# A change to a kernel

A Trainium2 kernel in Tile. Each change is traced through the code before it is run; then its result is given, and at the end why.

## The inputs

From the reference program:

~~~python
D_MODEL = 1024
BATCH = 1
SEQ = 256
DEPTH = 1
W_MIX = 1024
N_BRANCH = 3
W_A = W_MIX
H_A = 4
DH_A = W_A // H_A
MLSTM_CHUNK = 64
QK_CONV = 4
W_B = W_MIX
CONF_K = 31
W_C = W_MIX
H_C = 8
DH_C = W_C // H_C
G_C = 2
HPG_C = H_C // G_C
KV_W = G_C * DH_C
CMP_LEN = 32
CMP_STRIDE = 16
CMP_HIDDEN = 256
SLC_LEN = 64
N_SLC = 16
WINDOW = 512
NSA_QBLOCK = 64
NEG = -1e30
IN_SPLITS = (W_A, W_A, W_A, W_A, W_A, H_A, H_A,
             W_B, W_B, W_B,
             W_C, KV_W, KV_W, KV_W, KV_W, KV_W, KV_W, 3 * H_C, W_C,
             N_BRANCH * D_MODEL)
N_IN = sum(IN_SPLITS)
F_GATE_OFFSET = 5 * W_A + H_A
kernel_name = 'hybrid_mlstm_conformer_nsa_trunk'
_first_inputs = setup_inputs
_narrow_inputs = setup_inputs
~~~

The reference program's inputs, by name, type and shape:

~~~text
x: float32 [1, 256, 1024]
c: float32 [1, 1024]
w_ada: float32 [1, 1024, 3072]
b_ada: float32 [1, 3072]
norm_pre: float32 [1, 1024]
norm_post: float32 [1, 1024]
w_in: float32 [1, 1024, 14880]
b_in: float32 [1, 14880]
mlstm_conv_w: float32 [1, 4, 2048]
mlstm_conv_b: float32 [1, 2048]
mlstm_norm: float32 [1, 1024]
conf_dw_w: float32 [1, 31, 1024]
conf_dw_b: float32 [1, 1024]
conf_ln_g: float32 [1, 1024]
conf_ln_b: float32 [1, 1024]
nsa_cmp_pe: float32 [1, 2, 32, 128]
nsa_cmp_w1: float32 [1, 2, 4096, 256]
nsa_cmp_w2: float32 [1, 2, 256, 128]
w_branch: float32 [1, 3, 1024, 1024]
w_out: float32 [1, 1024, 1024]
~~~

## The kernel

This version passes the check below. Parts that the changes do not touch are left out, as marked.

~~~python
import collections
from contextlib import ExitStack
import numpy as np
import concourse.bass as bass
import concourse.tile as tile
from concourse import mybir
from concourse._compat import with_exitstack
from concourse.masks import make_identity
F32 = mybir.dt.float32
F32R = mybir.dt.float32r
AF = mybir.ActivationFunctionType
OP = mybir.AluOpType
AX = mybir.AxisListType
S = 256
D = 1024
KT = D // 128
H_A = 4
H_C = 8
CONF_K = 31
QK_CONV = 4
N_ADA = 3 * D
SIZES = dict(aq=1024, ak=1024, av=1024, ao=1024, az=1024, ai=4, af=4, ba=1024, bb=1024, bz=1024,
             cq=1024, ckc=256, cvc=256, cks=256, cvs=256, ckw=256, cvw=256, cg=24, cz=1024, mg=3072)
OFF = {}
_o = 0
for _n, _s in SIZES.items():
    OFF[_n] = _o
    _o += _s
N_IN = _o
VROW = ("av", "cv", "mg")
COLS = dict(av=("av",), cv=("cvs", "cvw"), mg=("mg",))
ORDER = [(n, 0) for n in ("ckc", "cvc", "cks", "ckw")] + [("cv", 0), ("cv", 1)] + [("cq", i) for i in range(4)]
for _i in range(H_A):
    ORDER += [("aq", _i), ("ak", _i)]
    if _i % 2 == 0:
        ORDER += [("av", _i), ("av", _i + 1)]
    ORDER += [("az", _i), ("bz", _i)]
ORDER += [(n, i) for n in ("ao", "cz", "mg") for i in range(SIZES[n] // 256)]
GROUP = {ng: i for i, ng in enumerate(ORDER)}
AI, AFG, CG, N_MISC = 0, 4, 8, 32
VB_MG = 1024 + 512 + N_MISC
PAR = {}
_c = 0
for _n, _s in (("c", 8), ("b_ada", 24), ("npre", 8), ("b_ba", 8), ("b_bb", 8), ("npost", 8),
               ("b_in", 2 * len(ORDER)), ("qkw", QK_CONV * 16), ("qkb", 16), ("anorm", 8), ("cw", CONF_K * 8), ("cb", 8),
               ("lng", 8), ("lnb", 8), ("pe", 64), ("w2", 512)):
    PAR[_n] = _c
    _c += _s
NPAR = _c
NEARLY = 56
CATCH = 7
BRANCHES = ((2, "c"), (0, "a"), (1, "b"))
AHEAD = {2: ((0, 1), ()), 0: ((0,), (1,)), 1: ((0, 1), ())}
HEAT = (5, 3, 6)
LEAD = 2
BANKS = dict(mm=3, sd=3, ml=2)
BIG, MID = 10, 3
RAWS, HIS, LOS = 4, 3, 3
GAP = 600.0
SLACK = 250.0
BACKLOG = 1500.0
ROOM = dict(act=900.0, dve=900.0)
class Loom:
    HOP = {"pe": 250.0, "act": 130.0, "dve": 150.0, "dma": 0.0}
    OWN = {"pe": 0.0, "act": 140.0, "dve": 125.0, "dma": 0.0}
    def __init__(self, pin):
        self.pin = pin
        self.free = dict(pe=0.0, act=0.0, dve=0.0, dma=1750.0)
        self.due = {}
        self.last = {}
        self.floor = {}
        self.turn = {}
        self.rings = {}
        self.table = None
        self.window, self.busy, self.cold = 0, 0.0, False
        self.tasks = []
        self.fill = []
        self.forcing = 0
        self.run = False
    def alloc(self, tile, tag, bufs):
        ring = self.rings.setdefault(tag, dict(free=[0.0] * bufs, live=collections.deque()))
        if not ring["free"]:
            old = ring["live"].popleft()
            ring["free"].append(self.last.get(old, 0.0))
        self.floor[tile.tensor.name] = min(ring["free"])
        ring["free"].remove(min(ring["free"]))
        ring["live"].append(tile.tensor.name)
        return tile
    def drop(self, *tiles):
        for t in tiles:
            for ring in self.rings.values():
                if t.tensor.name in ring["live"]:
                    ring["live"].remove(t.tensor.name)
                    ring["free"].append(self.last.get(t.tensor.name, 0.0))
    def slot(self, tag, n=1):
        while tag in self.rings and len(self.rings[tag]["free"]) < n and not self.forcing:
            yield self.now() + 300
        if tag in self.rings and len(self.rings[tag]["free"]) >= n:
            yield sorted(self.rings[tag]["free"])[n - 1] + self.HOP["pe"]
    @staticmethod
    def span(ap):
        return ap.offset, ap.offset + sum(n_ * abs(s_) - abs(s_) for s_, n_ in list(ap.ap)[1:]) + 1
    def when(self, engine, ap):
        known = self.due.get(ap.tensor.name)
        if not known:
            return 0.0
        lo, hi = self.span(ap)
        t = 0.0
        for (a, b), (end, by) in known.items():
            if a < hi and lo < b:
                t = max(t, end + (self.HOP if by != engine else self.OWN)[engine])
        return t
    def until(self, engine, *aps):
        return max(self.when(engine, a) for a in aps) + (SLACK if engine == "pe" else 0.0)
# ... lines 115 to 134 left out
    def clocked(self, start, cost):
        w = int(start // 3413)
        while self.window < w:
            self.cold = self.busy < (0.9 if self.cold else 0.5) * 3413
            self.busy = 0.0
            self.window += 1
        self.busy += cost * (2 if self.cold else 1)
        return cost * (2 if self.cold else 1)
    @staticmethod
    def width(a):
        return int(np.prod(a.shape[1:]))
    def issue(self, engine, op, fn, args, kw):
# ... lines 147 to 173 left out
        return inst
    def load(self, queue, dst, src):
        self.pin(queue.dma_start(dst, src))
        bytes_ = 128 * 4 * self.width(dst) if dst.shape[0] == 128 else 0
        start = max(self.free["dma"], self.floor.get(dst.tensor.name, 0.0) + 1270)
        self.free["dma"] = end = self.done("dma", start, bytes_ / 400, [dst], [])
        self.due[dst.tensor.name][self.span(dst)] = (end + 900, "dma")
    def room(self, engine):
        return self.free[engine] - ROOM[engine]
    def now(self):
        return self.free["pe"]
    def weave(self):
        while True:
            full = self.free["dve"] > self.now() + BACKLOG
            task = next((t for t in self.tasks if t[0] <= self.now() and not (full and t[3] == 3)), None)
            if task is None:
                break
            self.step(task)
        while self.fill and self.free["dve"] < self.now() + GAP:
            self.step(self.fill[0])
            if self.fill[0][2]:
                self.fill.pop(0)
    def step(self, task):
        try:
            task[0] = next(task[1])
        except StopIteration:
            task[2] = True
            if task in self.tasks:
                self.tasks.remove(task)
    def spawn(self, gen, rank=2):
        task = [0.0, gen, False, rank]
        i = next((i for i, t in enumerate(self.tasks) if t[3] > rank or (t[3] == rank == 1)), len(self.tasks))
        self.tasks.insert(i, task)
        return task
    def need(self, task):
        self.forcing += 1
        while not task[2]:
            self.step(task)
        self.forcing -= 1
    def calm(self, engine, ap):
        yield self.until(engine, ap)
        while self.run and not self.forcing:
            yield self.now() + 300
    def after(self, *tasks):
        for t in tasks:
            while not t[2]:
                if self.forcing:
                    self.need(t)
                else:
                    yield self.now() + 300
class Line:
    def __init__(self, loom, engine, name):
        self.loom, self.engine, self.name = loom, engine, name
    def __getattr__(self, op):
        fn = getattr(self.engine, op)
        return lambda *args, **kw: self.loom.issue(self.name, op, fn, args, kw)
@with_exitstack
def trunk(ctx: ExitStack, tc, xtok, wada, wave0, wgrp, wmisc, w1, wbr, wout, par, vbias, out):
    nc = tc.nc
    const = ctx.enter_context(tc.tile_pool(name="const", bufs=1))
    mid = ctx.enter_context(tc.tile_pool(name="mid", bufs=MID))
    vrow = ctx.enter_context(tc.tile_pool(name="vrow", bufs=2))
    raws = ctx.enter_context(tc.tile_pool(name="raws", bufs=RAWS))
    his = ctx.enter_context(tc.tile_pool(name="his", bufs=HIS))
    los = ctx.enter_context(tc.tile_pool(name="los", bufs=LOS))
    big = ctx.enter_context(tc.tile_pool(name="big", bufs=BIG))
    work = ctx.enter_context(tc.tile_pool(name="work", bufs=2))
    dram = ctx.enter_context(tc.tile_pool(name="dram", bufs=1, space=bass.MemoryType.DRAM))
    psum = ctx.enter_context(tc.tile_pool(name="psum", bufs=4, space=bass.MemoryType.PSUM))
    loom = Loom(tc.keep_in_program_order)
    act, dve, pe = [Line(loom, e, n) for e, n in ((nc.scalar, "act"), (nc.vector, "dve"), (nc.tensor, "pe"))]
    pool = nc.gpsimd
    until, weave, spawn, need, drop = loom.until, loom.weave, loom.spawn, loom.need, loom.drop
    def bigt(name, dt=F32, shape=None):
        return big.tile(shape or [128, KT, S], dt, name=name, tag="big")
    def midt(name, shape):
        return mid.tile(shape, F32, name=name, tag="mid")
    def vbt(name):
        return vrow.tile([128, D], F32, name=name, tag="vb")
    def bank(name, kind="mm"):
        return loom.alloc(psum.tile([128, 512], F32, name=name, tag=kind, bufs=BANKS[kind]), kind, BANKS[kind])
    def ringt(pool_, shape, name, tag, bufs, dt=F32):
        return loom.alloc(pool_.tile(shape, dt, name=name, tag=tag, bufs=bufs), tag, bufs)
    def rawt(shape, name):
        return ringt(raws, shape, name, "raw", RAWS)
    def mm(o, l, r, start, stop, **kw):
        return pe.matmul(o, l, r, start=start, stop=stop, **kw)
    def flip(o, a):
        return pe.transpose(o, a, ident)
    ones = const.tile([128, 128], F32, name="ones")
    pool.memset(ones, 1.0)
    eps = const.tile([128, 1], F32, name="eps")
    pool.memset(eps, 1e-6)
    warm = const.tile([128, 1], F32, name="warm")
    def heat(n):
        ps = bank("ps_heat")
        for _ in range(n):
            mm(ps[:, 0:128], ones, ones, True, True)
        drop(ps)
    x_sb = bigt("x_sb", shape=[128, 2, D])
    p_sb = const.tile([128, NPAR], F32, name="p_sb")
    loom.load(nc.scalar, p_sb[:, 0:NEARLY], par[:, 0:NEARLY])
    for t in range(2):
        loom.load(nc.sync, x_sb[:, t], xtok[:, D * t:D * t + D])
    heat(HEAT[0])
    act.activation(warm, ones[:, 0:1], AF.Sqrt)
    def pc(name, i=0, n=1):
        return p_sb[:, PAR[name] + i:PAR[name] + i + n]
    ident = const.tile([128, 128], F32, name="ident")
    make_identity(nc, ident)
    cb = const.tile([128, D], F32, name="cb")
    ps_cb = [bank("ps_cb", "sd") for _ in range(2)]
    for i in range(2):
        for j in range(4):
            mm(ps_cb[i][:, 128 * j:128 * j + 128], pc("c", 4 * i + j).broadcast_to([128, 128]), ident, True, True)
        dve.tensor_copy(cb[:, 512 * i:512 * i + 512], ps_cb[i])
        drop(ps_cb[i])
    def causal(o, rows_ge_cols, fill):
        pool.affine_select(out=o, in_=o, compare_op=OP.is_ge, fill=fill, base=0,
                           pattern=[[-1, 128]] if rows_ge_cols else [[1, 128]],
                           channel_multiplier=1 if rows_ge_cols else -1)
    upper = const.tile([128, 128], F32, name="upper")
    pool.memset(upper, 1.0)
    causal(upper, False, 0.0)
    m_dec = const.tile([128, S], F32, name="m_dec")
    pool.memset(m_dec, 0.0)
    causal(m_dec[:, 0:128], False, 1e30)
    msk0 = const.tile([128, 272], F32, name="msk0")
    msk1 = const.tile([128, 528], F32, name="msk1")
    pool.memset(msk0, 0.0)
    pool.memset(msk1, 0.0)
    for m in (msk0[:, 0:128], msk0[:, 128:256], msk1[:, 0:128], msk1[:, 400:528]):
        causal(m, True, -1e30)
    keep = const.tile([128, 2, 16], F32, name="keep")
    pool.memset(keep, 1.0)
    for m, b, f in ((msk0[:, 256:272], 0, -1e30), (msk1[:, 384:400], 1, -1e30),
                    (keep[:, 0], 0, 0.0), (keep[:, 1], 1, 0.0)):
        pool.affine_select(out=m, in_=m, compare_op=OP.is_ge, fill=f, base=128 * b - 31,
                           pattern=[[-16, 16]], channel_multiplier=1)
    def split(raw, hi, lo):
        yield until("act", raw)
        act.copy(hi, raw)
        yield until("dve", hi)
        dve.tensor_tensor(lo, raw, hi, op=OP.subtract)
    order = []
    for n, i in ORDER:
        if n != "mg":
            order.append(("wgrp", (GROUP[n, i],), 2, 1))
    vb_mg = {}
    def load_vb(b):
        vb_mg[b] = vbt("vb_mg")
        loom.load(nc.sync, vb_mg[b], vbias[:, VB_MG + D * b:VB_MG + D * b + D].broadcast_to([128, D]))
    for b, _ in BRANCHES:
        order.append(lambda b=b: load_vb(b))
        for c in range(2):
            order += [("wgrp", (GROUP["mg", 4 * b + 2 * q + i],), 2, 1) for q in AHEAD[b][c] for i in range(2)]
            order += [("wbr", (b, 2 * c + i), 2, 1) for i in range(2)]
    order += [("wout", (p,), 2, 1) for p in range(4)]
    vb_kv = const.tile([128, 512 + N_MISC], F32, name="vb_kv")
    wm = work.tile([128, KT * N_MISC], F32, name="wm", tag="mv_")
    vb_av = vbt("vb_av")
    order.insert(1, lambda: loom.load(nc.sync, p_sb[:, NEARLY:], par[:, NEARLY:]))
    order.insert(2, lambda: loom.load(nc.sync, wm, wmisc))
    order.insert(4, lambda: loom.load(nc.sync, vb_kv, vbias[:, 1024:VB_MG].broadcast_to([128, 512 + N_MISC])))
    order.insert(9, lambda: loom.load(nc.sync, vb_av, vbias[:, 0:1024].broadcast_to([128, D])))
    arrays = dict(wgrp=wgrp, wbr=wbr, wout=wout)
    loads = collections.deque(order)
    halves = collections.deque()
    ready = collections.deque()
    held = [0, 0]
    def prefetch():
        while loads and held[0] + held[1] < RAWS:
            entry = loads.popleft()
            if callable(entry):
# ... lines 348 to 351 left out
            src = arrays[a][i] if i else arrays[a]
            loom.load(nc.sync, raw, src)
            held[0] += 1
            for h in range(n):
                halves.append(((a,) + i, raw[:, 1024 * h:1024 * h + 1024], h == n - 1))
    def stage():
        prefetch()
        for entry in list(ready):
            if not halves:
                need(entry[3])
        key, raw, last = halves.popleft()
        hi = ringt(his, [128, 1024], "w_hi", "hi", HIS, F32R)
        lo = ringt(los, [128, 1024], "w_lo", "lo", LOS, F32R)
        def work_():
            yield from split(raw, hi, lo)
            if last:
                drop(raw)
                held[0] -= 1
                prefetch()
        ready.append((key, hi, lo, spawn(work_(), 0)))
    def part(name, *i):
        while (loads or halves) and len(ready) < 1 + LEAD:
            stage()
        key, hi, lo, task = ready.popleft()
        assert key == (name,) + i, (key, name, i)
        need(task)
        return hi, lo
    def rsqrt(v, r, t):
        dve.reciprocal(r, v)
        act.activation(r, r, AF.Sqrt)
        yield until("dve", r)
        dve.tensor_tensor(t, r, v, op=OP.mult)
        dve.scalar_tensor_tensor(t, t, -0.5, r, op0=OP.mult, op1=OP.mult)
        dve.scalar_tensor_tensor(r, t, 1.5, r, op0=OP.add, op1=OP.mult)
    def at_once(gen):
        for _ in gen:
            pass
    xn = bigt("xn")
    xnf = xn.rearrange("p k s -> p (k s)")
    ptr = [bank("ps_x", kind) for kind in ("mm", "sd", "ml", "ml")]
    ss, r, v = [work.tile([128, 2], F32, name=f"x{n}", bufs=1) for n in "srv"]
    rrow = const.tile([128, S], F32, name="rrow")
    def evac_x(i):
        dve.tensor_tensor(xn[:, 2 * i:2 * i + 2], ptr[i].rearrange("p (k s) -> p k s", k=2),
                          rrow[:, None, :].broadcast_to([128, 2, S]), op=OP.mult)
        drop(ptr[i])
    for t in range(2):
        act.activation(xnf[:, D * t:D * t + D], x_sb[:, t], AF.Square, accum_out=ss[:, t:t + 1])
        for k in range(KT):
            flip(ptr[k // 2][:, 256 * (k % 2) + 128 * t:256 * (k % 2) + 128 * t + 128],
                 x_sb[:, t, 128 * k:128 * k + 128])
    act.activation(r, ss, AF.Sqrt, bias=eps, scale=1.0 / D)
    heat(HEAT[1])
    def x_norm():
        dve.reciprocal(r, r)
        dve.tensor_tensor(v, v, r, op=OP.mult)
        dve.tensor_tensor(v, v, r, op=OP.mult)
        dve.scalar_tensor_tensor(r, v, -3.0, r, op0=OP.add, op1=OP.mult)
        ps = bank("ps_rx")
        for t in range(2):
            mm(ps[:, 128 * t:128 * t + 128], r[:, t:t + 1].broadcast_to([128, 128]), ident, True, True)
        act.mul(rrow, ps[:, 0:S], -0.5)
        drop(ps)
    adac = const.tile([128, 24], F32, name="adac")
    def ada_dot(row, j):
        return dve.scalar_tensor_tensor(row, row, 1.0, cb, op0=OP.mult, op1=OP.mult, accum_out=adac[:, j:j + 1])
# ... lines 418 to 420 left out
    acol = const.tile([128, 8], F32, name="acol")
    bcol = const.tile([128, 8], F32, name="bcol")
# ... lines 423 to 425 left out
        raw = rawt([128, 2, D], "a_raw")
# ... lines 427 to 469 left out
        def w0(f, j, w, x, start, stop):
            c = (f % 4) * 256 + j * 128
            mm(banks[f][:, j * S:(j + 1) * S], w[f // 4][:, c:c + 128], x[:, k], start, stop, skip_group_check=True)
# ... lines 473 to 481 left out
    gather4 = const.tile([128, 32], F32, name="gather4")
# ... lines 483 to 486 left out
    def u_gen():
        for f in range(8):
            sg = ringt(work, [128, S], "sg", "t256", 2)
            act.activation(sg, banks[f][:, S:2 * S], AF.Sigmoid, bias=pc("b_bb", f))
            yield until("dve", sg) if f > 2 else 0.0
            dve.scalar_tensor_tensor(u[:, f, 1:], banks[f][:, 0:S], pc("b_ba", f), sg, op0=OP.add, op1=OP.mult)
            drop(banks[f], sg)
            if f > 2:
                yield loom.now()
# ... lines 496 to 504 left out
    def feat(o, hi, lo, x_hi, x_lo):
        for k in range(KT):
            w = hi[:, k * 128:k * 128 + 128]
            mm(o, w, x_hi[:, k], k == 0, False)
            mm(o, w, x_lo[:, k], False, False)
            if k % 2 == 1:
                weave()
        for k in range(KT):
            mm(o, lo[:, k * 128:k * 128 + 128], x_hi[:, k], False, k == KT - 1)
            if k % 4 == 3:
                weave()
    def group_feat(name, i, evac):
        g = GROUP[name, i]
        for j in range(2):
            hi, lo = part("wgrp", g)
            ps = bank("ps_f")
            feat(ps[:, 0:S], hi, lo, h_hi, h_lo)
            evac(2 * i + j, ps[:, 0:S], pc("b_in", 2 * g + j))
    def tok(source, x_hi, x_lo, evac):
        pss = [bank("ps_t") for _ in range(2)]
        for h in range(4):
            hi, lo = part(*source(h // 2))
            for t in range(2):
# ... lines 528 to 537 left out
                if h == 3:
                    evac(t, ps)
    def group_tok(name, c, evac):
        tok(lambda i: ("wgrp", GROUP[name, 2 * c + i]), h_hi, h_lo, evac)
    def evac_fn(dst, fn=AF.Identity):
        def f(t, ps, b):
            act.activation(dst(t), ps, fn, bias=b)
        return f
# ... lines 546 to 560 left out
    def conv_gen():
        for f in range(0, 8, 2):
            if f == 2:
                need(g_u)
            yield from dwconv([u[:, f], u[:, f + 1]], lambda e: u[:, f + e, 1:], CONF_K,
                              lambda j, e: pc("cw", j * 8 + f + e), lambda e: pc("cb", f + e), "acc")
    def fold(a):
        dve.tensor_tensor(a[:, 0:2], a[:, 0:2], a[:, 2:4], op=OP.add)
        dve.tensor_tensor(a[:, 0], a[:, 0], a[:, 1], op=OP.add)
    def lnorm_gen():
# ... lines 571 to 575 left out
        ps = bank("ps_mu", "sd")
# ... lines 577 to 594 left out
        ps = bank("ps_rc", "sd")
        for t in range(2):
            mm(ps[:, t:t + 1], a[:, 0, 128 * t:128 * t + 128], ones[:, 0:1], True, True)
        v, r, n = [work.tile([128, 2], F32, name=f"rc{i}", bufs=1) for i in range(3)]
# ... lines 599 to 604 left out
        ps = bank("ps_rc", "sd")
# ... lines 606 to 612 left out
        for h in range(2):
            c = u[:, 4 * h:4 * h + 4, 1:]
            dve.tensor_tensor(c, c, r[:, None, :].broadcast_to([128, 4, S]), op=OP.mult)
    def conf_tail(y_hi, y_lo):
        for h in range(2):
            yield until("act", u[:, 4 * h + 3, 1:])
            for k in range(4 * h, 4 * h + 4):
                act.activation(u[:, k, 1:], u[:, k, 1:], AF.Silu, bias=pc("lnb", k), scale=pc("lng", k))
            for k in range(4 * h, 4 * h + 4, 2):
                yield until("dve", u[:, k + 1, 1:])
                dve.tensor_tensor(zb[:, k:k + 2], zb[:, k:k + 2], u[:, k:k + 2, 1:], op=OP.mult)
                yield from ysplit(zb, y_hi, y_lo, k)
    def ysplit(y, y_hi, y_lo, k):
        yield until("act", y[:, k:k + 2])
        act.copy(y_hi[:, k:k + 2], y[:, k:k + 2])
        yield until("dve", y_hi[:, k:k + 2])
        dve.tensor_tensor(y_lo[:, k:k + 2], y[:, k:k + 2], y_hi[:, k:k + 2], op=OP.subtract)
    def raw_slot():
        held[1] += 1
        while held[0] + held[1] > RAWS:
            yield loom.now() + 300
    def raw_free(raw):
        drop(raw)
        held[1] -= 1
        prefetch()
    def gate_gen():
# ... lines 639 to 647 left out
        gp = const.tile([128, 8], F32, name="gp")
# ... lines 649 to 652 left out
        ps = bank("ps_g", "sd")
        flip(ps[0:8, 0:128], gp)
        grow = const.tile([8, 128], F32, name="grow")
# ... lines 656 to 658 left out
        scratch = dram.tile([8, 128], F32, name="scratch")
# ... lines 660 to 663 left out
    kk = [const.tile([128, 528], F32, name=f"kk{g}") for g in range(2)]
    vtok = midt("vtok", [128, 2, 2, 256])
    vcmp = [const.tile([128, 128], F32, name=f"vcmp{g}") for g in range(2)]
    for g in range(2):
        pool.memset(vcmp[g], 0.0)
    def cmp_gen(j):
# ... lines 670 to 675 left out
        ps = bank("ps_c1", "sd")
        def load(c):
            w = rawt([128, 8, 256], "w1_raw")
            loom.load(nc.sync, w, w1[4 * j + c])
            return w
# ... lines 681 to 698 left out
        ps = bank("ps_c2", "sd")
        for f in range(2):
            mm(ps[:, 32 * f:32 * f + 32], part[:, 128 * f:128 * f + 128], gather4, True, True)
        hid = work.tile([128, 64], F32, name="hid", tag="hid")
# ... lines 703 to 706 left out
        t = work.tile([128, 64], F32, name="gt", tag="gt")
# ... lines 708 to 711 left out
        act.activation(t, t, AF.Tanh, scale=0.7978845608028654)
# ... lines 713 to 737 left out
    def cmp_both():
        yield from cmp_gen(1)
        yield from cmp_gen(0)
    tokm = const.tile([128, 2, N_MISC], F32, name="tokm")
    gsig = const.tile([128, 2, 24], F32, name="gsig")
    acols = const.tile([128, 2, 4], F32, name="acols")
    thr = const.tile([128, 2, 4], F32, name="thr")
    mrow = const.tile([128, S], F32, name="mrow")
    pool.memset(mrow, 0.0)
    mspread = midt("mspread", [128, 4 * S])
    def misc_gen():
        yield until("pe", wm)
        yield from loom.slot("ml")
        ps = bank("ps_m", "ml")
# ... lines 752 to 761 left out
        ps = bank("ps_m", "ml")
# ... lines 763 to 773 left out
        def small(name):
            return work.tile([128, 2, 4], F32, name=name, tag=name, bufs=1)
# ... lines 776 to 797 left out
        ps = bank("ps_b", "ml")
# ... lines 799 to 808 left out
        ps = bank("ps_r", "ml")
# ... lines 810 to 822 left out
        scratch = dram.tile([4, S], F32, name="mscr")
# ... lines 824 to 826 left out
        ps = bank("ps_mt", "ml")
# ... lines 828 to 834 left out
        act.activation(thr, thr, AF.Exp, scale=-1.0)
        yield loom.now() + 4000
        loom.load(nc.sync, mspread, scratch.rearrange("h s -> (h s)")[None, :].broadcast_to([128, 4 * S]))
    SC = 128.0 ** -0.5
    def nsa_gen(qs, oc, ptc):
        for g in range(2):
            for t in range(2):
                pm = bigt("pm", shape=[128, 4, 528])
                mx = work.tile([128, 3, 4], F32, name="mx", tag="mx")
                def two(ap):
                    w = ap[:, 256:384]
                    return bass.AP(tensor=w.tensor, offset=w.offset, ap=[list(w.ap[0]), [144, 2], [1, 128]])
                def segments(ap):
                    if t == 0:
                        return [ap[:, 256:272], ap[:, 0:128], ap[:, 128:256]]
                    return [ap[:, 384:400], ap[:, 0:256], two(ap)]
                segs = [[], [], []]
                msk = segments(msk1 if t else msk0)
                def score(j):
                    q = qs[:, 4 * g + j, 128 * t:128 * t + 128]
                    ps = bank("ps_s", "sd")
                    if t == 0:
                        mm(ps[:, 0:272], q, kk[g][:, 128:400], True, True)
                        return segments(ps)
                    mm(ps[:, 0:256], q, kk[g][:, 0:256], True, True)
                    ps2 = bank("ps_s", "sd")
                    mm(ps2[:, 0:272], q, kk[g][:, 256:528], True, True)
                    w = ps2[:, 0:128]
                    return [ps2[:, 128:144], ps[:, 0:256],
                            bass.AP(tensor=w.tensor, offset=w.offset, ap=[list(w.ap[0]), [144, 2], [1, 128]])]
# ... lines 865 to 882 left out
                sm = work.tile([128, 3, 4], F32, name="sm", tag="sm")
# ... lines 884 to 905 left out
                for i in range(3):
                    z = sm[:, i, :, None] if len(full[i].shape) == 3 else sm[:, i, :, None, None]
                    dve.tensor_tensor(full[i], full[i], z.broadcast_to(list(full[i].shape)), op=OP.mult)
                    yield loom.room("dve")
                yield until("pe", pm)
# ... lines 911 to 916 left out
                def flips(c, kind, kt):
                    w = 16 if kind == 2 else 128
                    yield from loom.slot("sd")
                    pt = bank("ps_p", "sd")
                    for j in range(4):
                        flip(pt[0:w, 128 * j:128 * j + 128], pm[:, j, c:c + w])
                    yield until("act", pt)
                    if kind == 2:
                        act.copy(ptc[0:16, :], pt[0:16, :])
                        drop(pt)
                        return vcmp[g], ptc
                    p_t = ringt(work, [128, 512], "p_t", "p_t", 2)
                    act.copy(p_t, pt)
                    drop(pt)
                    return vtok[:, kt, kind, 128 * g:128 * g + 128], p_t
                ops = yield from flips(*blocks[0])
                for b in range(len(blocks)):
                    v, p_t = ops
                    if b + 1 < len(blocks):
                        ops = yield from flips(*blocks[b + 1])
                    yield until("pe", p_t)
                    mm(po, v, p_t, b == 0, b == len(blocks) - 1)
                yield until("act", po)
                act.copy(oc[:, 4 * g:4 * g + 4, 128 * t:128 * t + 128], po.rearrange("p (j q) -> p j q", j=4))
                drop(po)
    def qk_gen(pre, dst, e0, *deps):
        yield from loom.after(*deps)
        yield until("act", pre)
        yield from dwconv([pre[:, 0], pre[:, 1]], lambda e: dst[:, e], QK_CONV,
                          lambda j, e: pc("qkw", 16 * j + e0 + e), lambda e: pc("qkb", e0 + e), "qacc")
        drop(pre)
        yield from loom.calm("act", dst)
        act.activation(dst, dst, AF.Silu)
    st = work.tile([128, 4, 2, 6], F32, name="st", tag="st", bufs=1)
    mv = work.tile([128, 4, 2, 2], F32, name="mv", tag="mv", bufs=1)
    dab = work.tile([128, 4, 2], F32, name="dab", tag="dab", bufs=1)
    def weigh_gen(h, mq, mk, w, *deps):
        yield from loom.after(*deps)
        yield until("pe", mq, mk)
        yield from loom.slot("ml")
        ps = bank("ps_qk", "ml")
# ... lines 958 to 963 left out
        dve.scalar_tensor_tensor(w[:, 0:256], pb[:, 0:256], acols[:, 0, h:h + 1], m_dec,
                                 op0=OP.subtract, op1=OP.add)
        dve.scalar_tensor_tensor(w[:, 256:384], pb[:, 128:256], acols[:, 1, h:h + 1], m_dec[:, 0:128],
                                 op0=OP.subtract, op1=OP.add)
        yield until("act", w)
        act.activation(w, w, AF.Exp, scale=-1.0)
        yield until("dve", w)
        dve.scalar_tensor_tensor(w, ps[:, 0:384], 1.0 / 16, w, op0=OP.mult, op1=OP.mult)
        drop(ps)
    def head_gen(h, w, v, num, *deps):
        yield from loom.after(*deps)
        yield until("pe", w, v)
        for t in range(2):
            yield from loom.slot("ml")
            pn = bank("ps_n", "ml")
            for s in range(t + 1):
                c = 128 * t if s == 0 else 256
                mm(pn[:, 0:257], w[:, c:c + 128], v[:, s], s == 0, s == t)
            yield until("act", pn)
            act.activation(dab[:, h, t:t + 1], pn[:, 256:257], AF.Abs)
            act.copy(num[:, 2 * h + t], pn[:, 0:256])
            drop(pn)
            yield until("dve", num[:, 2 * h + t])
            dve.bn_stats(st[:, h, t], num[:, 2 * h + t])
            dve.bn_aggr(mv[:, h, t], st[:, h, t])
    def hnorm_gen(num, ga):
        f = work.tile([128, 4, 2], F32, name="hf_", tag="hf_", bufs=1)
        v2 = work.tile([128, 4, 2], F32, name="hv_", tag="hv_", bufs=1)
        dve.tensor_tensor(f, dab, thr.rearrange("p t h -> p h t"), op=OP.max)
        dve.reciprocal(f, f)
        dve.tensor_tensor(v2, f, f, op=OP.mult)
        dve.tensor_tensor(v2, v2, mv[:, :, :, 1], op=OP.mult)
        dve.tensor_scalar(v2, v2, 1e-5, None, op0=OP.add)
        v3 = work.tile([128, 4, 2], F32, name="hw_", tag="hw_", bufs=1)
        v4 = work.tile([128, 4, 2], F32, name="hx_", tag="hx_", bufs=1)
        yield from rsqrt(v2, v3, v4)
        dve.tensor_tensor(f, f, v3, op=OP.mult)
        for h in range(4):
            for t in range(2):
                hn = num[:, 2 * h + t]
                dve.tensor_scalar(hn, hn, mv[:, h, t, 0:1], f[:, h, t:t + 1], op0=OP.subtract, op1=OP.mult)
            yield until("pe", num)
            yield from loom.slot("ml")
            pt = bank("ps_ht", "ml")
            for t in range(2):
                for i in range(2):
                    flip(pt[:, 256 * i + 128 * t:256 * i + 128 * t + 128], num[:, 2 * h + t, 128 * i:128 * i + 128])
            gg = ga[:, 2 * h:2 * h + 2]
            yield until("dve", pt)
            dve.tensor_tensor(gg, pt.rearrange("p (i q) -> p i q", i=2), gg, op=OP.mult)
            drop(pt)
    g_conv = [0.0, conv_gen(), False]
    loom.fill.append(g_conv)
    for j, n in enumerate(("ckc", "cvc")):
        group_feat(n, 0, evac_fn(lambda t, j=j: ckv[:, j, t]))
    g_cmp = spawn(cmp_both())
    g_misc = spawn(misc_gen())
    def evac_kk(slc):
        o = (128, 0) if slc else (256, 400)
        def f(t, ps, b):
            for i in range(2):
                act.activation(kk[t][:, o[i]:o[i] + 128], ps[:, 128 * i:128 * i + 128], AF.Identity, bias=b)
        return f
    for n, ev in (("cks", evac_kk(True)), ("ckw", evac_kk(False))):
        group_feat(n, 0, ev)
    group_tok("cv", 0, lambda t, ps: dve.tensor_tensor(vtok[:, t].rearrange("p a b -> p (a b)"), ps, vb_kv[:, 0:512],
                                                       op=OP.add))
    qs = bigt("qs")
    for i in range(4):
        group_feat("cq", i, evac_fn(lambda t: qs[:, t]))
    oc = bigt("oc")
    ptc = const.tile([128, 512], F32, name="ptc")
    pool.memset(ptc, 0.0)
    def nsa_all():
        yield from loom.after(g_cmp, g_misc)
        yield until("pe", *kk)
        yield from nsa_gen(qs, oc, ptc)
    g_nsa = spawn(nsa_all())
    g_head, g_w = [], []
    def silu_gen(h, *deps):
        yield from loom.after(*deps)
        for z in (ga, zb):
            if h < 3:
                yield from loom.calm("act", z[:, 2 * h:2 * h + 2])
            act.activation(z[:, 2 * h:2 * h + 2], z[:, 2 * h:2 * h + 2], AF.Silu)
    g_silu = []
    num = bigt("num")
    ga = bigt("ga")
    zb = bigt("zb")
    for h in range(4):
        qk = work.tile([128, 4, S], F32, name="qk")
        deps = g_head[-1:]
        for e0, n in ((0, "aq"), (8, "ak")):
            pre = ringt(work, [128, 2, 1 + S], "pre", "pre", 2)
            pool.memset(pre[:, :, 0:1], 0.0)
            group_feat(n, h, evac_fn(lambda t: pre[:, t % 2, 1:]))
            deps.append(spawn(qk_gen(pre, qk[:, e0 // 4:e0 // 4 + 2], e0 + 2 * h, *deps[-1:]), 1))
        if h:
            g_silu.append(spawn(silu_gen(h - 1, deps[-1]), 1))
        w = work.tile([128, 384], F32, name="wt", tag="wt", bufs=1)
        g_w.append(spawn(weigh_gen(h, qk[:, 0:2], qk[:, 2:4], w, *deps), 1))
        if h % 2 == 0:
            v2 = work.tile([128, 2, 2, 257], F32, name="mv_")
            pool.memset(v2[:, :, :, 256:257], 1.0)
            def evac_av(t, ps):
                dve.tensor_tensor(v2[:, :, t, 0:256], ps.rearrange("p (a b) -> p a b", a=2),
                                  vb_av[:, 256 * h:256 * h + 512].rearrange("p (a b) -> p a b", a=2), op=OP.add)
            group_tok("av", h // 2, evac_av)
        g_head.append(spawn(head_gen(h, w, v2[:, h % 2], num, g_w[-1]), 1))
        group_feat("az", h, evac_fn(lambda t: ga[:, t]))
        group_feat("bz", h, evac_fn(lambda t: zb[:, t]))
        for t in deps:
            need(t)
    g_silu.append(spawn(silu_gen(3, g_w[-1]), 1))
    def gated(t, s, y, scale=None):
        if y is ga:
            yield from loom.after(*g_silu)
        yield until("dve", s)
        if scale is None:
            dve.tensor_tensor(y[:, t], y[:, t], s, op=OP.mult)
        else:
            dve.scalar_tensor_tensor(y[:, t], y[:, t], scale, s, op0=OP.mult, op1=OP.mult)
        drop(s)
    late_ = []
    def evac_cz(t, ps, b):
        if len(late_) > 1:
            need(late_[-2])
        s = ringt(work, [128, S], "sz", "t256", 2)
        act.activation(s, ps, AF.Silu, bias=b)
        late_.append(spawn(gated(t, s, oc), 1))
    def evac_ao(t, ps, b):
        if len(late_) > 1:
            need(late_[-2])
        s = ringt(work, [128, S], "sz", "t256", 2)
        act.activation(s, ps, AF.Sigmoid, bias=b)
        late_.append(spawn(gated(t, s, ga, pc("anorm", t)), 1))
    for i in range(4):
        group_feat("ao", i, evac_ao)
    need(g_nsa)
    yc_hi, yc_lo = bigt("yc_hi", F32R), bigt("yc_lo", F32R)
    def split_c():
        for k in range(0, KT, 2):
            while len(late_) < 10 + k:
                yield loom.now() + 300
            yield from loom.after(*late_[8 + k:10 + k])
            yield from ysplit(oc, yc_hi, yc_lo, k)
    g_c = spawn(split_c(), 1)
    for i in range(4):
        group_feat("cz", i, evac_cz)
    gprow = midt("gprow", [128, D])
    need(g_head[-1])
    for t in late_:
        need(t)
    ysides = {}
    def branch_a():
        yield from hnorm_gen(num, ga)
        y_hi, y_lo = bigt("ya_hi", F32R), bigt("ya_lo", F32R)
        ysides["a"] = y_hi, y_lo
        for k in range(0, KT, 2):
            yield from ysplit(ga, y_hi, y_lo, k)
    c_done = [0.0, None, False]
    def branch_b():
        yield from loom.after(g_conv)
        yield from lnorm_gen()
        yield from loom.after(c_done)
        y_hi, y_lo = bigt("yb_hi", F32R), bigt("yb_lo", F32R)
        ysides["b"] = y_hi, y_lo
        yield from conf_tail(y_hi, y_lo)
    g_a, g_b, g_gate = spawn(branch_a(), 3), spawn(branch_b(), 3), spawn(gate_gen(), 3)
    ysides["c"] = yc_hi, yc_lo
    before = {2: [g_c], 0: [g_a], 1: [g_conv, g_b]}
    merged = bigt("merged", shape=[128, 2, D])
    gates, g_sig, lasts = {}, {}, []
    def sig(g):
        yield until("act", g)
        act.activation(g, g, AF.Sigmoid)
    def mix_gate(b, c):
        gs = loom.alloc(work.tile([128, 2, 512], F32, name="gs", tag="qk"), "gs", 2)
        gates[b, c] = gs
        def evac(t, ps):
            dve.tensor_tensor(gs[:, t], ps, vb_mg[b][:, 512 * c:512 * c + 512], op=OP.add)
            g_sig[b, c, t] = spawn(sig(gs[:, t]), 1)
        group_tok("mg", 2 * b + c, evac)
    def msplit(c):
        for f in range(4 * c, 4 * c + 4, 2):
            yield until("pe", *[merged[:, t, 128 * f:128 * f + 256] for t in range(2)])
            yield from loom.slot("sd")
            pt = bank("ps_mf", "sd")
            for i in range(2):
                for t in range(2):
                    flip(pt[:, 256 * i + 128 * t:256 * i + 128 * t + 128], merged[:, t, 128 * (f + i):128 * (f + i) + 128])
            q = pt.rearrange("p (a b) -> p a b", a=2)
            yield until("act", pt)
            act.copy(m_hi[:, f:f + 2], q)
            yield until("dve", m_hi[:, f:f + 2])
            dve.tensor_tensor(m_lo[:, f:f + 2], q, m_hi[:, f:f + 2], op=OP.subtract)
            drop(pt)
    for st_, (i, n) in enumerate(BRANCHES):
        for c in range(2):
            for q in AHEAD[i][c]:
                mix_gate(i, q)
            for g in before[i]:
                need(g)
            if st_ == 2 and c == 0:
                m_hi, m_lo = bigt("m_hi", F32R), bigt("m_lo", F32R)
            gs = gates[i, c]
            def evac_br(t, ps):
                need(g_sig[i, c, t])
                m = merged[:, t, 512 * c:512 * c + 512]
                if st_ == 0:
                    dve.tensor_tensor(m, ps, gs[:, t], op=OP.mult)
                else:
                    dve.tensor_tensor(gs[:, t], ps, gs[:, t], op=OP.mult)
                    dve.tensor_tensor(m, m, gs[:, t], op=OP.add)
            tok(lambda q: ("wbr", i, 2 * c + q), *ysides[n], evac_br)
            drop(gs)
            if st_ == 2:
                lasts.append(spawn(msplit(c), 1))
        c_done[2] = True
    need(g_gate)
    xt = bigt("xt")
    loom.load(nc.sync, xt.rearrange("p a b -> p (a b)"), xtok)
    po = [[bank(f"ps_out{t}{c}", "ml" if t else "sd") for c in range(2)] for t in range(2)]
    parts = []
    def out_mm(t, c, f):
        hi, lo = parts[f]
        ts = slice(128 * t, 128 * t + 128)
        w = slice(512 * c, 512 * c + 512)
        mm(po[t][c], m_hi[:, f, ts], hi[:, w], f == 0, False)
        mm(po[t][c], m_hi[:, f, ts], lo[:, w], False, False)
        mm(po[t][c], m_lo[:, f, ts], hi[:, w], False, f == KT - 1)
    tail = KT - 3
    for f in range(KT):
        parts.append(part("wout", f // 2))
        if f % 4 == 0:
            need(lasts[f // 4])
        if f < tail:
            for t in range(2):
# ... lines 1202 to 1207 left out
    def weigh(t, c):
        dve.tensor_tensor(res[t][:, c], po[t][c], gprow[:, 512 * c:512 * c + 512], op=OP.mult)
    def finish(t, c, n=1):
        m = 512 // n
        for i in range(n):
            o = res[t][:, c, m * i:m * i + m]
            at = 512 * c + m * i
            dve.scalar_tensor_tensor(o, o, rs[t], xt[:, D * t + at:D * t + at + m], op0=OP.mult, op1=OP.add)
            nc.sync.dma_start(out[128 * t:128 * t + 128, at:at + m], o)
    for t in range(2):
        for fs in (range(tail, KT - 1), range(KT - 1, KT)) if t == 0 else (range(tail, KT),):
            for c in range(2):
                for f in fs:
                    out_mm(t, c, f)
        r, v, n = [work.tile([128, 1], F32, name=f"o{x}", tag=f"o{x}") for x in "rvn"]
        ss = [work.tile([128, 1], F32, name=f"ss{c}", tag=f"ss{c}") for c in range(2)]
        rs.append(r)
        res.append(midt("res", [128, 2, 512]))
        for c in range(2):
            scr = work.tile([128, 512], F32, name="sqo", tag="p_t")
# ... lines 1228 to 1232 left out
        else:
            finish(0, 1)
        act.activation(r, ss[1], AF.Sqrt, bias=ss[0], scale=1.0 / D)
        act.activation(v, ss[1], AF.Identity, bias=ss[0], scale=1.0 / D)
        if t == 1:
            weigh(t, 1)
# ... lines 1239 to 1243 left out
def pack(x, c, w_ada, b_ada, norm_pre, norm_post, w_in, b_in, mlstm_conv_w, mlstm_conv_b, mlstm_norm, conf_dw_w,
         conf_dw_b, conf_ln_g, conf_ln_b, nsa_cmp_pe, nsa_cmp_w1, nsa_cmp_w2, w_branch, w_out):
    def arr(a):
        return np.asarray(a)
    def cc(a):
        return np.ascontiguousarray(a)
    x = arr(x)[0]
    w_in, b_in = arr(w_in)[0], arr(b_in)[0]
    def ktiles(w):
        k, n = w.shape
        return w.reshape(k // 128, 128, n).transpose(1, 0, 2).reshape(128, -1)
    def cols(v):
        return v.reshape(-1, 128).T
# ... lines 1257 to 1261 left out
    a["wada"] = cc(np.stack(pairs))
    o = OFF["ba"], OFF["bb"]
    w0 = np.stack([w_in[:, o[0]:o[0] + 1024].reshape(D, 8, 128), w_in[:, o[1]:o[1] + 1024].reshape(D, 8, 128)], 2)
    a["wave0"] = cc(w0.reshape(8, 128, 2048))
    def group(n, i):
        if n in VROW:
            w = np.concatenate([w_in[:, OFF[m]:OFF[m] + SIZES[m]] for m in COLS[n]], 1)
            return ktiles(w[512 * (i % 2):512 * (i % 2) + 512, 512 * (i // 2):512 * (i // 2) + 512])
        w = ktiles(w_in[:, OFF[n] + 256 * i:OFF[n] + 256 * i + 256])
        return w.reshape(128, 8, 2, 128).transpose(0, 2, 1, 3).reshape(128, 2048)
    a["wgrp"] = cc(np.stack([group(n, i) for n, i in ORDER]))
    wm = np.zeros((D, N_MISC), w_in.dtype)
    bm = np.zeros((N_MISC,), b_in.dtype)
    for at, n in ((AI, "ai"), (AFG, "af"), (CG, "cg")):
        wm[:, at:at + SIZES[n]] = w_in[:, OFF[n]:OFF[n] + SIZES[n]]
        bm[at:at + SIZES[n]] = b_in[OFF[n]:OFF[n] + SIZES[n]]
    a["wmisc"] = cc(ktiles(wm))
    w1 = arr(nsa_cmp_w1)[0].reshape(2, 4, 8, 128, 256).transpose(0, 1, 3, 2, 4)
# ... lines 1280 to 1283 left out
    a["wout"] = cc(wo.reshape(4, 128, 2 * D))
    p = np.zeros((128, NPAR), b_in.dtype)
    def put(name, v):
        p[:, PAR[name]:PAR[name] + v.shape[1]] = v
    put("c", cols(arr(c).reshape(-1)))
    put("b_ada", cols(arr(b_ada)[0]))
    put("npre", cols(arr(norm_pre)[0]))
    put("npost", cols(arr(norm_post)[0]))
    put("b_in", np.concatenate([cols(b_in[OFF[n] + 256 * i:OFF[n] + 256 * i + 256]) if n not in VROW
                                else np.zeros((128, 2), b_in.dtype) for n, i in ORDER], 1))
    put("b_ba", cols(b_in[OFF["ba"]:OFF["ba"] + 1024]))
    put("b_bb", cols(b_in[OFF["bb"]:OFF["bb"] + 1024]))
    put("qkw", cols(arr(mlstm_conv_w)[0].reshape(-1)))
    put("qkb", cols(arr(mlstm_conv_b)[0]))
    put("anorm", cols(arr(mlstm_norm)[0]))
    put("cw", cols(arr(conf_dw_w)[0].reshape(-1)))
    put("cb", cols(arr(conf_dw_b)[0]))
    put("lng", cols(arr(conf_ln_g)[0]))
    put("lnb", cols(arr(conf_ln_b)[0]))
    put("pe", cols(arr(nsa_cmp_pe)[0].reshape(-1)))
    put("w2", arr(nsa_cmp_w2)[0].reshape(4, 128, 128).transpose(1, 0, 2).reshape(128, 512))
    a["par"] = p
    rows = [b_in[OFF[n]:OFF[n] + SIZES[n]] for n in ("av", "cvs", "cvw")] + [bm, b_in[OFF["mg"]:OFF["mg"] + SIZES["mg"]]]
    a["vbias"] = cc(np.concatenate(rows).reshape(1, -1))
    return a
def kernel(**inputs):
    import concourse.bacc as _bacc
    from concourse.bass_utils import run_bass_kernel_spmd as _run
    arrays = pack(**inputs)
    nc = _bacc.Bacc("TRN2", target_bir_lowering=False, num_devices=1, dynamic_dma_scratch_size=1024)
    args = [nc.dram_tensor(f"in_{n}_dram", a.shape, mybir.dt.from_np(a.dtype), kind="ExternalInput").ap()
            for n, a in arrays.items()]
    args.append(nc.dram_tensor("out_0_dram", (S, D), F32, kind="ExternalOutput").ap())
    with tile.TileContext(nc) as tc:
        trunk(tc, *args)
    r = _run(nc, [{f"in_{n}_dram": a for n, a in arrays.items()}], core_ids=[0])
    return r.results[0]["out_0_dram"].reshape(1, S, D)
~~~

## The check

Each version is built for the chip and then run in the instruction-level simulator with its race detector on. The run must end, and the outputs must be finite and agree with the reference within bounds. A version can fail by a data race, a semaphore race, a deadlock, NaN or inf, wrong values, a read of memory that it has not written, or a refusal by the build. The simulator fills memory that was never written with NaN and refuses most reads of bytes that still belong to an earlier tile. Tile gives a tile its slot at its first write; tiles of one tag take their slots in the order in which the code first writes them, while other ready work may be reordered; a deadlock over slots is found when the kernel is built. The race detector takes semaphore waits and drains, with what follows from them, as order. Queue order serves between TensorE's matmuls and transposes, except in the row-tile case below; on another engine it does not order a compute instruction's write after an earlier compute instruction's read, whatever the distance. It also counts as data races, when nothing orders them, two engines on one PSUM bank and 32-partition quadrant, reads included; two matmuls from different row tiles of one tiling mode into one bank and quadrant; and two Pool instructions in which different Q7 cores both read or both write the same 16 partitions, the cores being counted from each operand's start partition. A wait on an engine's compute instruction covers its earlier compute instructions. Most reads of SBUF or PSUM bytes last written under another tensor's name are refused, padding included.

## Change 1, to the kernel above

~~~diff
--- before.py
+++ after.py
@@ -27,18 +27,22 @@
     OFF[_n] = _o
     _o += _s
 N_IN = _o
-VROW = ("av", "cv", "mg")
-COLS = dict(av=("av",), cv=("cvs", "cvw"), mg=("mg",))
+VROW = ("av", "cv", "az", "ao", "mg")
+COLS = dict(av=("av",), cv=("cvs", "cvw"), az=("az",), ao=("ao",), mg=("mg",))
 ORDER = [(n, 0) for n in ("ckc", "cvc", "cks", "ckw")] + [("cv", 0), ("cv", 1)] + [("cq", i) for i in range(4)]
 for _i in range(H_A):
     ORDER += [("aq", _i), ("ak", _i)]
     if _i % 2 == 0:
         ORDER += [("av", _i), ("av", _i + 1)]
-    ORDER += [("az", _i), ("bz", _i)]
+    else:
+        ORDER += [("az", _i - 1), ("az", _i)]
+    ORDER += [("bz", _i)]
 ORDER += [(n, i) for n in ("ao", "cz", "mg") for i in range(SIZES[n] // 256)]
 GROUP = {ng: i for i, ng in enumerate(ORDER)}
 AI, AFG, CG, N_MISC = 0, 4, 8, 32
 VB_MG = 1024 + 512 + N_MISC
+VB_AZ = VB_MG + 3 * D
+VB_AO = VB_AZ + D
 PAR = {}
 _c = 0
 for _n, _s in (("c", 8), ("b_ada", 24), ("npre", 8), ("b_ba", 8), ("b_bb", 8), ("npost", 8),
@@ -316,7 +320,14 @@
         yield until("dve", hi)
         dve.tensor_tensor(lo, raw, hi, op=OP.subtract)
     order = []
+    vb_a = {}
+    def load_vb_a(n):
+        vb_a[n] = vbt("vb_" + n)
+        at = VB_AZ if n == "az" else VB_AO
+        loom.load(nc.sync, vb_a[n], vbias[:, at:at + D].broadcast_to([128, D]))
     for n, i in ORDER:
+        if n in ("az", "ao") and i == 0:
+            order.append(lambda n=n: load_vb_a(n))
         if n != "mg":
             order.append(("wgrp", (GROUP[n, i],), 2, 1))
     vb_mg = {}
@@ -986,7 +997,7 @@
             yield until("dve", num[:, 2 * h + t])
             dve.bn_stats(st[:, h, t], num[:, 2 * h + t])
             dve.bn_aggr(mv[:, h, t], st[:, h, t])
-    def hnorm_gen(num, ga):
+    def hnorm_gen(num, ga, y_hi, y_lo):
         f = work.tile([128, 4, 2], F32, name="hf_", tag="hf_", bufs=1)
         v2 = work.tile([128, 4, 2], F32, name="hv_", tag="hv_", bufs=1)
         dve.tensor_tensor(f, dab, thr.rearrange("p t h -> p h t"), op=OP.max)
@@ -998,19 +1009,29 @@
         v4 = work.tile([128, 4, 2], F32, name="hx_", tag="hx_", bufs=1)
         yield from rsqrt(v2, v3, v4)
         dve.tensor_tensor(f, f, v3, op=OP.mult)
+        nb = work.tile([128, 4, 2], F32, name="hb_", tag="hb_", bufs=1)
+        dve.scalar_tensor_tensor(nb, mv[:, :, :, 0], -1.0, f, op0=OP.mult, op1=OP.mult)
+        yield until("act", nb)
         for h in range(4):
             for t in range(2):
                 hn = num[:, 2 * h + t]
-                dve.tensor_scalar(hn, hn, mv[:, h, t, 0:1], f[:, h, t:t + 1], op0=OP.subtract, op1=OP.mult)
-            yield until("pe", num)
+                act.activation(hn, hn, AF.Identity, scale=f[:, h, t:t + 1], bias=nb[:, h, t:t + 1])
+            hn = num[:, 2 * h:2 * h + 2]
+            yield until("dve", hn)
+            dve.tensor_tensor(hn, hn, ga[:, :, 256 * h:256 * h + 256], op=OP.mult)
+            yield until("pe", hn)
             yield from loom.slot("ml")
             pt = bank("ps_ht", "ml")
             for t in range(2):
                 for i in range(2):
                     flip(pt[:, 256 * i + 128 * t:256 * i + 128 * t + 128], num[:, 2 * h + t, 128 * i:128 * i + 128])
-            gg = ga[:, 2 * h:2 * h + 2]
-            yield until("dve", pt)
-            dve.tensor_tensor(gg, pt.rearrange("p (i q) -> p i q", i=2), gg, op=OP.mult)
+            yield until("act", pt)
+            for i in range(2):
+                act.mul(y_hi[:, 2 * h + i], pt[:, 256 * i:256 * i + 256], pc("anorm", 2 * h + i))
+            yield until("dve", y_hi[:, 2 * h:2 * h + 2])
+            for i in range(2):
+                dve.scalar_tensor_tensor(y_lo[:, 2 * h + i], pt[:, 256 * i:256 * i + 256], pc("anorm", 2 * h + i),
+                                         y_hi[:, 2 * h + i], op0=OP.mult, op1=OP.subtract)
             drop(pt)
     g_conv = [0.0, conv_gen(), False]
     loom.fill.append(g_conv)
@@ -1042,13 +1063,13 @@
     g_head, g_w = [], []
     def silu_gen(h, *deps):
         yield from loom.after(*deps)
-        for z in (ga, zb):
+        for z in [zb[:, 2 * h:2 * h + 2]] + ([ga[:, t, 256 * h - 256:256 * h + 256] for t in range(2)] if h % 2 else []):
             if h < 3:
-                yield from loom.calm("act", z[:, 2 * h:2 * h + 2])
-            act.activation(z[:, 2 * h:2 * h + 2], z[:, 2 * h:2 * h + 2], AF.Silu)
+                yield from loom.calm("act", z)
+            act.activation(z, z, AF.Silu)
     g_silu = []
     num = bigt("num")
-    ga = bigt("ga")
+    ga = bigt("ga", shape=[128, 2, D])
     zb = bigt("zb")
     for h in range(4):
         qk = work.tile([128, 4, S], F32, name="qk")
@@ -1070,19 +1091,19 @@
                                   vb_av[:, 256 * h:256 * h + 512].rearrange("p (a b) -> p a b", a=2), op=OP.add)
             group_tok("av", h // 2, evac_av)
         g_head.append(spawn(head_gen(h, w, v2[:, h % 2], num, g_w[-1]), 1))
-        group_feat("az", h, evac_fn(lambda t: ga[:, t]))
+        if h % 2:
+            def evac_az(t, ps):
+                w_ = slice(256 * h - 256, 256 * h + 256)
+                dve.tensor_tensor(ga[:, t, w_], ps, vb_a["az"][:, w_], op=OP.add)
+            group_tok("az", h // 2, evac_az)
         group_feat("bz", h, evac_fn(lambda t: zb[:, t]))
         for t in deps:
             need(t)
     g_silu.append(spawn(silu_gen(3, g_w[-1]), 1))
-    def gated(t, s, y, scale=None):
-        if y is ga:
-            yield from loom.after(*g_silu)
+    def gated(s, y, *deps):
+        yield from loom.after(*deps)
         yield until("dve", s)
-        if scale is None:
-            dve.tensor_tensor(y[:, t], y[:, t], s, op=OP.mult)
-        else:
-            dve.scalar_tensor_tensor(y[:, t], y[:, t], scale, s, op0=OP.mult, op1=OP.mult)
+        dve.tensor_tensor(y, y, s, op=OP.mult)
         drop(s)
     late_ = []
     def evac_cz(t, ps, b):
@@ -1090,22 +1111,25 @@
             need(late_[-2])
         s = ringt(work, [128, S], "sz", "t256", 2)
         act.activation(s, ps, AF.Silu, bias=b)
-        late_.append(spawn(gated(t, s, oc), 1))
-    def evac_ao(t, ps, b):
-        if len(late_) > 1:
-            need(late_[-2])
-        s = ringt(work, [128, S], "sz", "t256", 2)
-        act.activation(s, ps, AF.Sigmoid, bias=b)
-        late_.append(spawn(gated(t, s, ga, pc("anorm", t)), 1))
-    for i in range(4):
-        group_feat("ao", i, evac_ao)
+        late_.append(spawn(gated(s, oc[:, t]), 1))
+    def ao_gate(s, y):
+        yield until("act", s)
+        act.activation(s, s, AF.Sigmoid)
+        yield from gated(s, y, *g_silu)
+    for c in range(2):
+        sao = midt("sao", [128, 2, 512])
+        def evac_ao(t, ps):
+            w_ = slice(512 * c, 512 * c + 512)
+            dve.tensor_tensor(sao[:, t], ps, vb_a["ao"][:, w_], op=OP.add)
+            late_.append(spawn(ao_gate(sao[:, t], ga[:, t, w_]), 1))
+        group_tok("ao", c, evac_ao)
     need(g_nsa)
     yc_hi, yc_lo = bigt("yc_hi", F32R), bigt("yc_lo", F32R)
     def split_c():
         for k in range(0, KT, 2):
-            while len(late_) < 10 + k:
+            while len(late_) < 6 + k:
                 yield loom.now() + 300
-            yield from loom.after(*late_[8 + k:10 + k])
+            yield from loom.after(*late_[4 + k:6 + k])
             yield from ysplit(oc, yc_hi, yc_lo, k)
     g_c = spawn(split_c(), 1)
     for i in range(4):
@@ -1116,11 +1140,9 @@
         need(t)
     ysides = {}
     def branch_a():
-        yield from hnorm_gen(num, ga)
         y_hi, y_lo = bigt("ya_hi", F32R), bigt("ya_lo", F32R)
         ysides["a"] = y_hi, y_lo
-        for k in range(0, KT, 2):
-            yield from ysplit(ga, y_hi, y_lo, k)
+        yield from hnorm_gen(num, ga, y_hi, y_lo)
     c_done = [0.0, None, False]
     def branch_b():
         yield from loom.after(g_conv)
@@ -1304,6 +1326,7 @@
     put("w2", arr(nsa_cmp_w2)[0].reshape(4, 128, 128).transpose(1, 0, 2).reshape(128, 512))
     a["par"] = p
     rows = [b_in[OFF[n]:OFF[n] + SIZES[n]] for n in ("av", "cvs", "cvw")] + [bm, b_in[OFF["mg"]:OFF["mg"] + SIZES["mg"]]]
+    rows += [b_in[OFF[n]:OFF[n] + SIZES[n]] for n in ("az", "ao")]
     a["vbias"] = cc(np.concatenate(rows).reshape(1, -1))
     return a
 def kernel(**inputs):
~~~

### Trace

1. The hunks in order.
- `VROW`, `COLS`, `ORDER`: az and ao become token-major groups; az pairs move to odd heads. `VB_AZ` = 1568 + 3072 = 4640, `VB_AO` = 5664.
- `load_vb_a`: two new tiles of tag `vb` (pool `vrow`, 2 slots), with loads placed in `order`.
- `hnorm_gen`: new tile `nb`, normalisation on ScalarE, gate multiplied before the flips, `y_hi`/`y_lo` written from `pt` (tag `ml`).
- `silu_gen`, `ga`: `ga` becomes [128, 2, 1024], tag `big`.
- `evac_az`: writes `ga` from PSUM plus `vb_a["az"]`.
- `gated`, `ao_gate`, `sao`: two new tiles of tag `mid` (3 slots).
- `split_c`: indices into `late_` shift by 4.
- `branch_a`: `ya_hi`, `ya_lo` are allocated before `hnorm_gen`.
- `pack`: `vbias` grows to 6688 columns.

2. Do `ORDER` and the consumer agree? Head 0 consumes aq0, ak0, av0, av1, bz0. Head 1 consumes aq1, ak1, then `group_tok("az", 0, ...)` = az0, az1, then bz1. Heads 2 and 3 repeat with av2, av3 and az2, az3. `group_tok("ao", c)` takes ao 2c and 2c+1. This is the sequence built in `ORDER`, so the assert in `part` holds. In `pack`, rows 1024 + 512 + 32 + 3072 end at 4640, where az begins; ao follows at 5664.

3. Positions in `order`. Before the inserts: ckc 0, cvc 1, cks 2, ckw 3, cv0 4, cv1 5, cq0..3 at 6..9, aq0 10, ak0 11, av0 12, av1 13, bz0 14, aq1 15, ak1 16, `load_vb_a("az")` 17, az0 18. The four inserts at 1, 2, 4, 9 all lie ahead of these, so `vb_av` is loaded at 9, `vb_az` at 21. First writes of tag `vb`: av, az, ao, mg2, mg0, mg1.

4. Does the `vb` ring close? `vb_av` takes slot one, `vb_az` slot two. `vb_ao` needs `vb_av` released; its last reader is `evac_av` at h = 2, fed by av2 and av3, whose loads precede the `vb_ao` load in `order` (after bz3). `vb_mg[2]` is loaded after cz3 and needs `vb_az`, last read by `evac_az` at h = 3. `vb_mg[0]` needs `vb_ao`, last read in `evac_ao`. Each freeing reader depends only on loads issued earlier. `prefetch` is bounded by `held[0] + held[1] < RAWS`, and the `vb_ao` entry is popped only after bz3's load, seven entries past av3, so av3 has been split by then. The branch for callables in `prefetch` is partly left out. `vb_a["az"]` exists at its use because its entry is popped before az0's. No cycle appears here.

5. The `mid` ring, by first write. `vtok` is written in `group_tok("cv", ...)`, and read until `nsa_gen` ends. `mspread` is written by the last line of `misc_gen`; its reader is not in the printed lines (`weigh_gen` is partly left out). `sao` c = 0 takes the third slot. `sao` c = 1 needs one of the three released, and its first write, `dve.tensor_tensor(sao[:, t], ps, ...)`, is pinned in program order on VectorE and comes before `need(g_nsa)`. The question: has every accessor of one of the three tiles been issued before that write?

6. Candidates. `g_nsa` may still be unfinished, so `vtok` cannot be relied on. For `mspread`: `head_gen(h)` waits on `g_w[h]`, and `silu_gen(3)` on `g_w[3]`; the loop forces only `deps`, which holds `g_head[h-1]` and the two qk tasks. So `g_w[0..2]` are forced, and `g_w[3]` is left to `weave`. It is rank 1, its deps are complete after the loop, and it has c = 0 of ao plus most of c = 1 (eight `part` calls, each 1024 columns of three-term matmuls) before the evacuation at `h == 3`. For `sao` 0: `ao_gate` needs all `g_silu`, hence `g_w[3]` too. Nothing forces either, since `need(late_[-2])` no longer stands in `evac_ao`. The `weave` calls inside `tok` are left out. If `g_w[3]` has finished by then, a slot comes through `mspread` or, a little later, `sao` 0. If it has not, the write would wait for later VectorE instructions, a slot deadlock. The time available is about four weight groups, against a few short instructions in `weigh_gen`, which favours completion.

7. Later `mid` tiles: `gprow` is written in `gate_gen`, spawned after `need(g_nsa)`, `need(g_head[-1])` and `need(t)` for all `late_`; by then vtok, mspread and both `sao` have all accessors issued. The two `res` tiles then find free slots beside `gprow`.

8. `drop(s)` with `s = sao[:, t]`: `drop` looks up `t.tensor.name` in the rings' live lists; `sao` was never passed to `alloc`, so the test `in ring["live"]` is false and nothing happens. The closures `evac_ao` and `evac_az` run inside their own loop trip, and `spawn` receives evaluated slices.

9. `ga` coverage. h = 1 writes columns 0:512 for t = 0, 1; h = 3 writes 512:1024. `silu_gen(1)` is spawned at h = 2, after az0/az1, over 0:512; `silu_gen(3)` after the loop, over 512:1024. Even h touches only `zb`. `ao_gate` multiplies after `loom.after(*g_silu)`; `g_silu` has four entries by then. Every byte is written before being read, with Silu once.

10. `late_`: four ao entries (0..3), cz entries 4..11. For k = 0, `late_[4:6]`; for k = 6, `late_[10:12]` with length 12. In `evac_cz`, the first call forces `late_[2]`, the third forces `late_[4]`, which frees the `t256` slot before the third `sz`.

11. Arithmetic in `hnorm_gen`. `hn*f + nb` with `nb = -mean*f` equals `(hn - mean)*f`. `num[:, 2h+t]` is token-major, [128, 256]; `num[:, 2h:2h+2]` indexes t, matching `ga[:, :, 256h:256h+256]`. After the flips, `pt[:, 256i:256i+256]` holds features 128(2h+i) onward by 256 tokens, so `pc("anorm", 2h+i)` is the right per-partition scale. `y_lo = pt*anorm - y_hi` has one PSUM tensor input, within the limit of one in the Trainium skill, "PSUM — Partial Sum Buffer". Scale and bias as [128,1] pointers are allowed on ScalarE; `mul` is an activation-engine multiply with such a pointer. ScalarE and VectorE share bank `pt`; Tile serialises two engines on one bank of a tensor, and `y_lo` also reads `y_hi`.

12. The `big` ring, 10 slots. `ya_hi` is now first written at head 0 while `num` is still live, so it cannot reuse `num`'s slot. Printed tiles live then: num, ga, zb, yc_hi, yc_lo, merged, plus `h_hi`, `h_lo` and `u` if these are `big` tiles (allocation left out): nine. `qs`, the `pm` tiles and `x_sb`, `xn` are finished. `oc` is released by `g_c`; `ya_hi` takes slot ten or `oc`'s, and `ya_lo` needs `oc`'s. `g_c` is rank 1, its deps are forced before `branch_a` is spawned, and `need(g_c)` follows the two `mix_gate` calls. `branch_a` first yields through `rsqrt` and several waits, while `g_c` has at most a few splits left. Ten fits exactly if `g_c` finishes first, which its rank favours. `yb_hi`, `yb_lo` wait on `c_done`, when yc_hi and yc_lo are finished. `ga` is first written later than before, at the same 8 KiB.

13. Weighing. Indices, layouts and operand rules close. The open risks are slot cycles: `sao` c = 1 (steps 5 and 6), and `ya_lo` against `oc` (step 12). Neither is certain. The riskiest new access is the first write of the second `sao`; it is closed by `g_w[3]` completing under `weave` long before the evacuation at `if h == 3`, not by a forcing line. The forecast is a pass, with a deadlock at build as the main alternative.

Verdict before the run: it passes the check (chance of passing: 60 in 100).

### Result

The version deadlocked.

~~~text
DeadlockException: Deadlock detected!
Tile merged_3889 (needed by I-4196, InstTensorTensor from kernel.py::151) is waiting for a slot of tag 'big' of pool 'big' (bufs=10); all of that tag's slots are held by ga_1649, h_hi_189, h_lo_190, num_1648, u_797, ya_hi_3898, ya_lo_3899, yc_hi_3604, yc_lo_3605, zb_1650.
Tile ps_t_4206 (needed by I-4217, InstMatmult from kernel.py::151) is waiting for a slot of tag 'mm' of pool 'psum' (bufs=3); all of that tag's slots are held by ps_t_4096, ps_t_4097, ps_t_4205.
Tile a_raw2_4262 (needed by I-4263, InstDMACopy from kernel.py::180) is waiting for a slot of tag 'raw' of pool 'raws' (bufs=4); all of that tag's slots are held by w_raw_4089, w_raw_4149, w_raw_4192, w_raw_4231.
If the tiles on a line above must be live at the same time, raise bufs= for their tag or give some of them another tag.
  line 1340, in kernel: with tile.TileContext(nc) as tc:
~~~

## Trying a fix

The first line of the message is decisive: `merged_3889` wants an eleventh slot of tag `big`, whose ten are held by `ga`, `h_hi`, `h_lo`, `num`, `u`, `ya_hi`, `ya_lo`, `yc_hi`, `yc_lo`, `zb`. Formerly `ya_hi` and `ya_lo` were first written after `hnorm_gen` had finished with `num`. The change writes them inside its head loop, so both overlap `num`. Branch c then writes `merged` from `evac_br` while `g_a` is only part way; the last reads of `num` and `ga` come later in VectorE and TensorE order. The `mm` and `raw` lines likely follow from that stall. A repair must issue all of `branch_a` before `merged`, with `oc` finished before `ya_lo`. Ordering does this within ten slots; an eleventh would cost 8 KiB per partition.

~~~diff
--- before.py
+++ after.py
@@ -1141,4 +1141,5 @@
     ysides = {}
     def branch_a():
+        yield from loom.after(g_c)
         y_hi, y_lo = bigt("ya_hi", F32R), bigt("ya_lo", F32R)
         ysides["a"] = y_hi, y_lo
@@ -1154,5 +1155,5 @@
     g_a, g_b, g_gate = spawn(branch_a(), 3), spawn(branch_b(), 3), spawn(gate_gen(), 3)
     ysides["c"] = yc_hi, yc_lo
-    before = {2: [g_c], 0: [g_a], 1: [g_conv, g_b]}
+    before = {2: [g_c, g_a], 0: [], 1: [g_conv, g_b]}
     merged = bigt("merged", shape=[128, 2, D])
     gates, g_sig, lasts = {}, {}, []
~~~

At the first `ya` writes, `oc` is finished and the eight other live tiles plus two make ten. `need(g_a)` now precedes every `evac_br`, so `num` and `ga` are releasable and `merged` is the ninth. Later, `yb_hi` and `yb_lo` replace `yc_hi` and `yc_lo`, again nine. Forcing `g_a` earlier takes `ml` banks, which no other unfinished printed task uses. The remaining risk is a second cycle in the left-out raw or gate code, or wrong values hidden until now. Chance of passing: 80 in 100.

The patched version passed the check.

The run confirms that ten `big` slots suffice once `branch_a` ends before `merged`; the patched version was not run on a chip. It cures the fault with more order than needed: "must issue all of `branch_a`" is too strong, since releasing `ga` alone frees a slot. It gives up overlapping branch a with branch c's `wbr` products. `loom.after(g_c)` was not tested alone, and the `mm` and `raw` readings lean on left-out lines. The cost given for an eleventh slot is a little low: slots of one tag have the size of its largest tile, here `pm` with 4 * 528 * 4 = 8448 bytes per partition.

## Why change 1 failed

The deciding rule comes from the code and the message: tag `big` has `BIG` = 10 slots, and a slot frees only after its tile's last access. In the original kernel the y tiles of branch a came only after `hnorm_gen`, when `num` had no reader left and could give back its slot. That order kept the count at ten.

On a chip. The build stops while the instructions are being ordered, so no program exists and nothing reaches a chip.

The trace in hindsight. Step 12 visited the right ring and miscounted. Its nine already included `merged` and did not include `oc`. While `oc` is live it occupies slot ten, so its release gives one slot and not two. Nine plus two is eleven, so "Ten fits exactly if `g_c` finishes first" is false.

The step saw that `num` stays live but did not ask which tile freed a slot in its place. The printed loop reads `ga` up to h = 3, after the `y_lo` write of h = 0 on the same engine.

Step 13 therefore ranked the second `sao` as riskiest. The patch leaves the `sao` lines unchanged, the patched version builds with them, and the message names no `mid` tile.

To carry over. When a change moves the first write of tiles of a shared tag earlier, or the last access of others later, list every tile of that tag live at that point, including any whose first write is fixed in order ahead of the last accesses of the others, and add them up against `bufs`. A released tile gives a slot back only if it was counted among the holders.
